# Transformer block with two attention branches, bidirectional state-space scan and gated MLP

A Trainium2 kernel in Tile, and a series of changes to it. Each change is traced through the code, then its result is given.

The kernel first records every operation in a `Plan`, with its engine, a priority key, an estimated duration and the earlier operations whose tile regions it touches. `Plan.run` plays this list through a model of the engines and slots, collects an `order`, and only then calls each `o.fn()` to emit the instruction, making a tile at its first use. Most weights arrive by DMA in chunks through `wchunk`, are split into a high and a low part, and are multiplied with three matmuls per term in `mm3`, accumulating in PSUM banks. Attention, convolution, scan, merge, output projection and MLP follow each other as phases set by `ph`, which overlap where their operands allow. The semaphores between engines and the reuse of slots are generated from the emitted accesses.

## The inputs

The reference program's inputs, by name, type and shape:

~~~text
x: float32 [1, 512, 1024]
c: float32 [1, 1024]
ctx: float32 [1, 256, 1024]
c_ctx: float32 [1024]
w_mod: float32 [1, 1024, 6144]
b_mod: float32 [1, 6144]
norm1: float32 [1, 1024]
norm2: float32 [1, 1024]
w_in: float32 [1, 1024, 7200]
a_sink: float32 [1, 8]
ssm_conv_w: float32 [1, 3, 1536]
ssm_conv_b: float32 [1, 1536]
ssm_A_log: float32 [1, 2, 16]
ssm_dt_bias: float32 [1, 2, 16]
ssm_D: float32 [1, 16]
ssm_norm: float32 [1, 1024]
c_q_norm: float32 [1, 64]
c_k_norm: float32 [1, 64]
w_oa: float32 [1, 512, 1024]
w_ob: float32 [1, 1024, 1024]
w_oc: float32 [1, 512, 1024]
w_out: float32 [1, 1024, 1024]
ffn_w_up: float32 [1, 1024, 2816]
ffn_w_gate: float32 [1, 1024, 2816]
ffn_conv_w: float32 [1, 3, 2816]
ffn_conv_b: float32 [1, 2816]
ffn_w_down: float32 [1, 2816, 1024]
final_norm: float32 [1024]
~~~

## The kernel

This version passes the check below. Parts that the changes do not touch are left out, as marked.

~~~python
import heapq
from bisect import insort as _insort
import numpy as np
import concourse.bass as bass
import concourse.tile as tile
from concourse import mybir
F32 = mybir.dt.float32
F32R = mybir.dt.float32r
AF = mybir.ActivationFunctionType
ALU = mybir.AluOpType
AX = mybir.AxisListType
PSUM = bass.MemoryType.PSUM
DRAM = bass.MemoryType.DRAM
EPS = 1e-6
NEG = -1.0e30
_COLS = {}
_n = 0
for _name, _w in (("cc", 16), ("norm1", 8), ("norm2", 8), ("ssmn", 8), ("bm1", 16), ("bm2", 16),
                  ("xw", 36), ("xb", 12), ("fw", 66), ("fb", 22), ("sel", 2), ("mhalf", 12)):
    _COLS[_name] = (_n, _n + _w)
    _n += _w
NCOLS = _n
_ROWS = {}
# ... lines 24 to 27 left out
NROWS = _n
_MATS = ["ident", "U", "Lo", "SL", "SU", "ones", "mL", "mR"]
KINDS = list(range(12))
def insort(lst, item):
    _insort(lst, item, key=lambda x: x[0])
class _View:
    def __init__(self, t, ops, sh, lo, hi, dtype):
        self.t, self.ops, self.sh, self.lo, self.hi, self.dtype = t, ops, sh, lo, hi, dtype
    @property
    def shape(self):
        return [self.hi - self.lo] + list(self.sh.shape)
    def _then(self, op, sh, lo=None, hi=None, dtype=None):
        return _View(self.t, self.ops + [op], sh, self.lo if lo is None else lo, self.hi if hi is None else hi, dtype or self.dtype)
    def __getitem__(self, key):
        key = key if isinstance(key, tuple) else (key,)
        if self.t.dram:
            return self._then(("get", key), self.sh)
        lo, hi, _ = key[0].indices(self.hi - self.lo)
        return self._then(("get", key), self.sh[key[1:]], self.lo + lo, self.lo + hi)
    def bitcast(self, dt):
        return self._then(("call", "bitcast", (dt,), {}), self.sh, dtype=dt)
    def unsqueeze(self, d):
        return self._then(("call", "unsqueeze", (d,), {}), np.expand_dims(self.sh, d - 1))
    def broadcast_to(self, shape):
        return self._then(("call", "broadcast_to", (shape,), {}), np.broadcast_to(self.sh, shape[1:]))
    def rearrange(self, pat, **kw):
        def side(x):
            out, grp = [], None
            for w in x.replace("(", " ( ").replace(")", " ) ").split():
                if w == "(":
                    grp = []
                elif w == ")":
                    out.append(grp)
                    grp = None
                elif grp is None:
                    out.append([w])
                else:
                    grp.append(w)
            return out[1:]
        if self.t.dram:
            return self._then(("call", "rearrange", (pat,), kw), self.sh)
        l, r = (side(x) for x in pat.split("->"))
        size = dict(kw)
        for n, grp in zip(self.sh.shape, l):
            known = int(np.prod([size[w] for w in grp if w in size]))
            for w in grp:
                if w not in size:
                    size[w] = n // known
        flat = [w for grp in l for w in grp]
        sh = self.sh.reshape([size[w] for w in flat]).transpose([flat.index(w) for grp in r for w in grp])
        sh = sh.reshape([int(np.prod([size[w] for w in grp])) for grp in r])
        return self._then(("call", "rearrange", (pat,), kw), sh)
    def real(self):
        v = self.t.got
        for op in self.ops:
            v = v[op[1]] if op[0] == "get" else getattr(v, op[1])(*op[2], **op[3])
        return v
    def span(self):
        return self.lo, self.hi, int(self.sh.min()), int(self.sh.max())
class _Tile:
    def __init__(self, pool, shape, dt, tag, bufs, name):
        self.pool, self.shape, self.dt, self.tag, self.bufs, self.name = pool, shape, dt, tag, bufs, name
        self.got, self.ops, self.left = None, [], 0
        self.log = []
        self.dram = pool.kw.get("space") == DRAM
    def make(self):
        self.got = self.pool.got.tile(self.shape, self.dt, tag=self.tag, name=self.name, bufs=self.bufs)
class _Pool:
    def __init__(self, kw, cost):
        self.kw, self.got, self.cm, self.tiles = kw, None, None, []
        self.open = self.close = None
class _Op:
    __slots__ = ("eng", "fn", "dur", "key", "deps", "users", "need", "tiles", "first", "ready", "start", "end", "lat", "got", "what")
class Plan:
    def __init__(self, tc):
        self.tc, self.nc = tc, tc.nc
        self.ops, self.prio, self.side, self.lane, self.n = [], 0, 0, "", 0
        self.queue, self.hold = {}, set()
        self.pools, self.lastpool = [], None
        nc = tc.nc
        self.act, self.dve, self.gps, self.pe, self.sp = (_Eng(self, e, n) for e, n in (
            (nc.scalar, "act"), (nc.vector, "dve"), (nc.gpsimd, "pool"), (nc.tensor, "pe"), (nc.sync, "dma")))
    def op(self, eng, fn, dur, reads, writes, lat=0.0, rmw=False):
        o = _Op()
        o.eng, o.fn, o.dur, o.key, o.lat = eng, fn, dur, (self.prio if eng == "pe" else self.side, len(self.ops)), lat
        o.deps, o.users, o.tiles, o.ready, o.start, o.end = set(self.hold), [], set(), 0.0, None, None
        for views, wr in ((reads, False), (writes, True)):
            for v in views:
                t = v.t
                o.tiles.add(t)
                dram = t.dram
                a, b, c, d = v.span()
                if t.pool.kw.get("space") == PSUM:
                    a, b, c, d = 0, 128, c // 512 * 512, d // 512 * 512 + 511
                keep = []
                for (q, w, s) in t.log:
                    hit = s[0] < b and a < s[1] and s[2] <= d and c <= s[3]
                    if dram:
                        hit = w and not wr
                    if hit and (wr or w):
                        o.deps.add(q)
                    if not (hit and wr and not dram and a <= s[0] and s[1] <= b and c <= s[2] and s[3] <= d):
                        keep.append((q, w, s))
                keep.append((o, wr, (a, b, c, d)))
                t.log = keep
        o.deps.discard(o)
        for t in o.tiles:
            o.deps.add(t.pool.open)
            if not t.ops:
                t.q.append(t)
            t.ops.append(o)
        self.ops.append(o)
        return o
    def pool(self, **kw):
        p = _Pool(kw, None)
        def enter():
            p.cm = self.tc.tile_pool(**kw)
            p.got = p.cm.__enter__()
        p.open = self.op("none", enter, 0.0, [], [])
        if self.lastpool:
            p.open.deps.add(self.lastpool)
        self.lastpool = p.open
        return p
    def shut(self, p):
        o = self.op("none", lambda: p.cm.__exit__(None, None, None), 0.0, [], [])
        for t in p.tiles:
            o.deps.update(t.ops)
        o.deps.add(self.lastpool)
        self.lastpool = o
    def tile(self, p, shape, dt, tag, bufs, lane=None):
        self.n += 1
        lane = self.lane if lane is None else lane
        t = _Tile(p, list(shape), dt, tag, p.kw["bufs"] if bufs is None else bufs, f"{tag}_{self.n}")
        p.tiles.append(t)
        t.q = self.queue.setdefault((id(p), tag, lane), [])
        t.lane = (id(p), tag, lane)
        t.cap = CAPS.get((tag, lane), 99)
        t.grp = (id(p), tag) if (tag, lane) in HOLD else None
        return _View(t, [], np.arange(int(np.prod(shape[1:]))).reshape(shape[1:]) if not t.dram else np.zeros(1, int), 0, shape[0], dt)
    def run(self):
# ... lines 168 to 181 left out
        while True:
# ... lines 183 to 225 left out
            while ev and ev[0][0] <= now + 1e-9:
                _, _, kind, o = heapq.heappop(ev)
                if kind == 0:
# ... lines 229 to 235 left out
                    for u in o.users:
# ... lines 237 to 239 left out
                        if u.need == 0:
                            if u.ready <= now + 1e-9:
                                insort(ready[u.eng], (u.key, u))
                            else:
                                seq += 1
                                heapq.heappush(ev, (u.ready, seq, 1, u))
                elif kind == 1:
                    insort(ready[o.eng], (o.key, o))
        if len(order) != len(self.ops):
            held = {}
            for o in self.ops:
                for t in o.tiles:
                    if t.got and t.left:
                        held.setdefault(t.tag, set()).add((t.lane[2], t.name, t.left, tuple(x.key for x in t.ops if x.end is None)[:3]))
            stuck = [(e, o.key, [(t.tag, t.lane[2]) for t in o.tiles if not t.got]) for e, r in ready.items() for _, o in r[:6]]
            raise RuntimeError(f"the plan stops at {len(order)} of {len(self.ops)} at {now}:\n" + "\n".join(map(str, stuck)) + "\n" + "\n".join(
                f"{k}: {v}" for k, v in held.items() if k in {x[0] for q in stuck for x in q[2]}))
        for o in self.ops:
            for t in o.tiles:
                t.got = None
        for o in order:
            for t in sorted(o.tiles, key=lambda t: t.name):
                if t.got is None:
                    t.make()
            o.got = o.fn()
        self.length = now
HOP = {("dve", "dve"): 0.127, ("act", "act"): 0.13, ("pool", "pool"): 0.1, ("pe", "act"): 0.2, ("pe", "dve"): 0.2, ("act", "pe"): 0.27, ("dve", "pe"): 0.26, ("act", "dve"): 0.142, ("dve", "act"): 0.128,
       ("dve", "pool"): 0.155, ("pool", "dve"): 0.07, ("pool", "act"): 0.08, ("dma", "act"): 0.0, ("dma", "dve"): 0.0, ("dma", "pool"): 0.0,
       ("dma", "pe"): 0.0, ("act", "dma"): 1.24, ("dve", "dma"): 1.22}
CAPS = {("b", k): v for k, v in (("pv", 1), ("tp", 2), ("pg", 2), ("pt", 1), ("fg", 2), ("ft", 1), ("chain", 3), ("mod", 1), ("merge", 3), ("yb", 1), ("dt", 1))}
CAPS["raw", "mod"] = 1
HOLD = {("b", k) for k in ("pv", "pg", "fg", "dt", "mod")}
_RATE = {"act": (0.833, 55.0), "dve": (1.042, 69.0), "pool": (1.9, 70.0)}
class _Eng:
    def __init__(self, plan, real, name):
        self._p, self._r, self._n = plan, real, name
    def __getattr__(self, m):
        def call(*args, **kw):
# ... lines 278 to 280 left out
            reads = [a for a in args[1:] if isinstance(a, _View)]
            for k, v in kw.items():
                if isinstance(v, _View):
                    (writes if k == "accum_out" else reads).append(v)
            n = max(int(np.prod(a.shape[1:])) for a in vs)
            lat = 0.0
            if self._n == "pe":
                n = int(np.prod(out.shape[1:]))
                if m == "transpose" or args[1].dtype == F32:
                    dur = 107.0 if m == "transpose" else max(400.0, n * 1.667)
                else:
                    dur = max(100.0, n * 0.4205)
                if not kw.get("start", True):
                    reads.append(out)
            elif self._n == "dma":
                side = out if isinstance(out, _View) else args[1]
                other = args[1] if side is out else out
                n = int(np.prod(side.shape if not (isinstance(side, _View) and side.t.dram) else other.shape))
                dur, lat = n * 4 / 360.0, 2200.0
            else:
                rate, fix = _RATE[self._n]
                if self._n == "dve" and m in ("tensor_scalar", "tensor_copy") and not any(a.t.pool.kw.get("space") == PSUM for a in vs):
                    rate = 0.53
                if self._n == "act":
                    fix += 93.0 * sum(isinstance(v, _View) for v in kw.values())
                if self._n == "dve" and m in ("tensor_scalar", "scalar_tensor_tensor"):
                    fix += 62.0 * sum(isinstance(v, _View) for v in args[2:4 if m == "tensor_scalar" else 3])
                if self._n == "pool" and kw.get("op") == ALU.pow:
                    rate, fix = 165.0, 300.0
                if m == "reciprocal":
# ... lines 311 to 315 left out
            res = lambda a: a.real() if isinstance(a, _View) else a
            def fn():
                return f(*[res(a) for a in args], **{k: res(v) for k, v in kw.items()})
            o = self._p.op(self._n, fn, dur / 1e3, reads, writes, lat / 1e3)
# ... lines 320 to 322 left out
def emit(tc, A, dbg=None):
    P = Plan(tc)
    act, dve, pool, pe, sync = P.act, P.dve, P.gps, P.pe, P.sp
    def T(pl, shape, dt=F32, tag=None, bufs=None, lane=None):
        return P.tile(pl, shape, dt, tag, bufs, lane)
    def DBG(name, ap):
        if dbg is not None and name in dbg:
            sync.dma_start(dbg[name], ap if ap.dtype == F32 else ap.bitcast(F32))
    def split(hi, lo, src, he=None, le=None):
        if he is None or he is act:
            act.activation(hi, src, AF.Copy)
        else:
            he.tensor_copy(hi, src)
        (le or dve).tensor_tensor(lo, src, hi.bitcast(F32), op=ALU.subtract)
    opened = {}
    def openp(name, **kw):
        opened[name] = P.pool(name=name, **kw)
        return opened[name]
    def closep(name):
        P.shut(opened.pop(name))
    def ph(n, lane="", side=None):
        P.prio, P.lane, P.side = n, lane, n if side is None else side
    cst = openp("cst", bufs=1, side="left")
    wp = openp("wp", bufs=3, side="left")
    fil = openp("fil", bufs=5, side="left")
    hp = openp("hp", bufs=1, side="left")
    yp = openp("yp", bufs=1, side="right")
    hcp = openp("hcp", bufs=1, side="right")
    psb = openp("psb", bufs=4, space=PSUM)
    psS = openp("psS", bufs=2, space=PSUM)
    dr = openp("dr", bufs=1, space=DRAM)
    def bank(shape=(128, 512), lane=None):
        return T(psb, list(shape), F32, "b", lane=lane)
    def S2(shape=(128, 1024)):
        return T(psS, list(shape), F32, "S")
    def ftile(shape=(128, 512), dt=F32):
        return T(fil, list(shape), dt, "f")
    def wchunk(src, le=None):
        raw = T(wp, [128, 1024], F32, "raw", bufs=3)
        sync.dma_start(raw, src)
        hi = T(wp, [128, 1024], F32R, "whi")
        lo = T(wp, [128, 1024], F32R, "wlo")
        split(hi, lo, raw, le=le)
        return hi, lo
    cols = T(cst, [128, NCOLS], F32, "cols")
    sync.dma_start(cols, A["cols"])
    mats = T(cst, [128, len(_MATS), 128], F32, "mats")
    sync.dma_start(mats, A["mats"])
    rows = T(cst, [128, NROWS], F32, "rows")
    cs = T(cst, [128, 2, 4, 64], F32, "cs")
    def col(name, i=None, j=None):
        a, b = _COLS[name]
        if i is None:
            return cols[:, a:b]
        return cols[:, a + i:a + (i + 1 if j is None else j)]
    def row(name):
        a, b = _ROWS[name]
        return rows[:, a:b]
    M = {n: mats[:, i, :] for i, n in enumerate(_MATS)}
    ident = M["ident"]
    def rstd(out, ss, n, scale):
        dve.tensor_scalar(out, ss, scale, EPS, op0=ALU.mult, op1=ALU.add)
        pool.tensor_tensor(out, out, col("mhalf", 0, n), op=ALU.pow)
# ... lines 386 to 452 left out
    def tok(tb, k):
        if tb < 4:
            return hh[:, k, tb * 128:(tb + 1) * 128], hl[:, k, tb * 128:(tb + 1) * 128]
        return ch[:, k, (tb - 4) * 128:(tb - 3) * 128], cl[:, k, (tb - 4) * 128:(tb - 3) * 128]
    def mm3(out, sh, sl, mh, ml, start, stop):
        pe.matmul(out, sh, mh, start=start, stop=False)
        pe.matmul(out, sh, ml, start=False, stop=False)
        pe.matmul(out, sl, mh, start=False, stop=stop)
    def gemm_fm(out, ws, mh, ml, n0, n1, start=True, stop=True):
        nk = len(ws)
        for k, (sh, sl) in enumerate(ws):
            mm3(out, sh, sl, mh[:, k, n0:n1], ml[:, k, n0:n1], start and k == 0, stop and k == nk - 1)
    def wk(c, nk=8, off=0):
        return [(c[0][:, off + k * 128:off + (k + 1) * 128], c[1][:, off + k * 128:off + (k + 1) * 128]) for k in range(nk)]
    def gemm_tm(out, chs, tb, width, per):
        for k in range(8):
            c = chs[k // per]
            o = (k % per) * width
            sh, sl = tok(tb, k)
            mm3(out, sh, sl, c[0][:, o:o + width], c[1][:, o:o + width], k == 0, k == 7)
    att = openp("att", bufs=1, side="left")
    def bc(ap, dim, shape):
        return ap.unsqueeze(dim).broadcast_to(shape)
    tabs = T(att, [128, 2, 2, 4, 64], F32, "tabs")
# ... lines 477 to 480 left out
    def rope(dst, src, br, qk, tb, nh):
        n = 2 * nh * 64
        t = [T(att, [128, 512], F32, f"t{i}")[:, 0:n] for i in (1, 2)]
        v4 = lambda x: x.rearrange("p (a h d) -> p a h d", a=2, h=nh)
        for j in range(2):
            tb2 = tabs[:, qk, j, tb:tb + 2] if br == 0 else cs[:, j, tb:tb + 2]
            dve.tensor_tensor(v4(t[j]), v4(src), bc(tb2, 2, [128, 2, nh, 64]), op=ALU.mult)
        d, t1, t2 = (x.rearrange("p (h e d) -> p h e d", e=2, d=32) for x in (dst, t[0], t[1]))
        dve.tensor_tensor(d[:, :, 0], t1[:, :, 0], t2[:, :, 1], op=ALU.subtract)
        dve.tensor_tensor(d[:, :, 1], t1[:, :, 1], t2[:, :, 0], op=ALU.add)
    def headnorm(src, nh2, n):
        sq = T(att, [128, 512], F32, "t1")[:, 0:n]
        act.activation(sq, src, AF.Square)
        s = T(att, [128, 16], F32, "hs", bufs=2)
        dve.reduce_sum(s[:, 0:nh2], sq.rearrange("p (h d) -> p h d", d=64), axis=AX.X)
        rstd(s[:, 0:nh2], s[:, 0:nh2], nh2, 1.0 / 64)
        o = src
        dve.tensor_tensor(o.rearrange("p (h d) -> p h d", d=64), src.rearrange("p (h d) -> p h d", d=64), bc(s[:, 0:nh2], 2, [128, nh2, 64]), op=ALU.mult)
        return o
    def kv_proj(br):
        chs = [wchunk(A["w_kv"][br * 2 + i], pool) for i in range(2)]
        V = T(att, [128, 6, 2, 128], F32R, "V")
# ... lines 503 to 558 left out
    def att_unit(br, u, V, kT, qT, y32):
        for hd in range(4):
            head = u * 4 + hd
            a, b = (slice(0, 64), slice(64, 128)) if hd % 2 == 0 else (slice(64, 128), slice(0, 64))
            for q0 in (0, 2):
                pts = []
                for qb in (q0, q0 + 1):
                    S = S2()
# ... lines 567 to 571 left out
                    else:
# ... lines 573 to 575 left out
                        for kt in range(lo, hi + 1):
                            base[kt] = 512 + (kt - lo) * 128
                        segs = [(256, 512, 512), (512, n1, lo * 128)]
                    for (c0, c1, ko) in segs:
                        for w in range(2):
                            pe.matmul(S[:, c0:c1], q, kT[:, u, w, ko:ko + c1 - c0], start=(w == 0), stop=(w == 1))
                    st = T(att, [128, 4], F32, "st", bufs=8)
                    if br == 1:
                        for kt, m in ((qb - 1, "mL"), (qb + 1, "mR")):
                            if 0 <= kt < 4:
                                sl = S[:, base[kt]:base[kt] + 128]
                                dve.tensor_tensor(sl, sl, M[m], op=ALU.add)
                    dve.reduce_max(st[:, 0:1], S[:, n0:n1], axis=AX.X, negate=True)
                    if br == 1:
                        dve.tensor_scalar(st[:, 0:1], st[:, 0:1], 0.125, nsink[:, head:head + 1], op0=ALU.mult, op1=ALU.min)
                    pt = T(att, [128, 768], F32, "p", bufs=4)
                    act.activation(pt[:, 0:n1 - n0], S[:, n0:n1], AF.Exp, bias=st[:, 0:1], scale=1.0 if br == 0 else 0.125, accum_out=st[:, 1:2])
                    if br == 1:
                        act.activation(st[:, 2:3], row("sink")[:, head:head + 1], AF.Exp, bias=st[:, 0:1])
                        dve.tensor_tensor(st[:, 1:2], st[:, 1:2], st[:, 2:3], op=ALU.add)
                    dve.reciprocal(st[:, 3:4], st[:, 1:2])
                    dve.tensor_scalar(pt[:, 0:n1 - n0], pt[:, 0:n1 - n0], st[:, 3:4], None, op0=ALU.mult)
                    pts.append((pt, {kt: x - n0 for kt, x in base.items()}))
                pv = bank((128, 256), lane="pv")
                groups = [(4, 5), (0, 1), (2, 3)] if br == 0 else [(4, 5), (q0, q0 + 1), (2,) if q0 == 0 else (1,)]
                for gi, kts in enumerate(groups):
                    on = [i for i in range(2) if kts[0] in pts[i][1]]
                    c0, c1 = on[0] * 128, (on[-1] + 1) * 128
                    tp = bank((128, 2, 256), lane="tp")
                    for j, kt in enumerate(kts):
                        for i in on:
                            pt, base = pts[i]
                            pe.transpose(tp[:, j, i * 128:(i + 1) * 128], pt[:, base[kt]:base[kt] + 128], ident)
                    phi = T(att, [128, 2, 256], F32R, "ph", bufs=2)
                    plo = T(att, [128, 2, 256], F32R, "pl", bufs=2)
                    n = len(kts)
                    split(phi[:, 0:n, c0:c1], plo[:, 0:n, c0:c1], tp[:, 0:n, c0:c1])
                    for j, kt in enumerate(kts):
                        for w, pw in enumerate((phi, plo)):
                            last = pe.matmul(pv[:, c0:c1], V[:, kt, u], pw[:, j, c0:c1], start=(gi == 0 and j == 0 and w == 0), stop=(gi == 2 and j == n - 1 and w == 1))
                tm = T(att, [128, 256], F32, "tm")
                act.activation(tm[a], pv[b], AF.Copy)
                dve.tensor_tensor(y32[a, head // 2, q0 * 128:(q0 + 2) * 128], pv[a], tm[a], op=ALU.add)
# ... lines 619 to 625 left out
    def halves(name, n):
        t = T(cst, [128, n], F32, name + "h")
        dve.tensor_scalar(t, col(name), 0.5, None, op0=ALU.mult)
        return t
    xwh, xbh = halves("xw", 36), halves("xb", 12)
    def conv_silu(out, p, w, b, acc):
        n = p.shape[-1]
        act.activation(acc, p, AF.Identity, bias=b, scale=w[1])
        dve.scalar_tensor_tensor(acc[:, 1:n], p[:, 0:n - 1], w[0], acc[:, 1:n], op0=ALU.mult, op1=ALU.add)
        dve.scalar_tensor_tensor(acc[:, 0:n - 1], p[:, 1:n], w[2], acc[:, 0:n - 1], op0=ALU.mult, op1=ALU.add)
        act.activation(out, acc, AF.Tanh)
        dve.scalar_tensor_tensor(out, out, 1.0, acc, op0=ALU.add, op1=ALU.mult)
    def xbc_tile(m):
        c = wchunk(A["w_x"][m], pool)
        w = [xwh[:, m * 3 + j:m * 3 + j + 1] for j in range(3)]
        b = xbh[:, m:m + 1]
        for seg in range(2 if m < 10 else 1):
            n = 512 if seg == 0 else 256
            p = bank((128, n), lane="fg")
            gemm_fm(p, wk(c), hh if seg == 0 else ch, hl if seg == 0 else cl, 0, n)
            acc = ftile((128, n))
            xo = ftile((128, n))
            conv_silu(xo, p, w, b, acc)
            if m >= 8 and seg == 0:
                dst = btc if m < 10 else ctc
                sync.dma_start(dst[m % 2], xo)
            if m < 10:
                nb = n // 128
                pt = bank((128, nb, 128), lane="ft")
                pr, P.prio = P.prio, P.side
                for t in range(nb):
                    pe.transpose(pt[:, t], xo[:, t * 128:(t + 1) * 128], ident)
                P.prio = pr
                xq = ftile((128, nb, 128))
                act.activation(xq, pt, AF.Copy)
                b0 = 0 if seg == 0 else 4
                if m < 8:
                    sync.dma_start(xsc[b0:b0 + nb, :, m * 128:(m + 1) * 128].rearrange("t p c -> p t c"), xq)
                else:
                    sync.dma_start(bsc[b0:b0 + nb, :, (m - 8) * 128:(m - 7) * 128].rearrange("t p c -> p t c"), xq)
# ... lines 666 to 726 left out
    def z_part():
        for n in range(4):
            chs = [wchunk(A["w_z"][n * 2 + i], pool) for i in range(2)]
            for pr in range(2):
                p = bank((128, 2, 256), lane="fg")
                for t in range(2):
                    gemm_tm(p[:, t], chs, pr * 2 + t, 256, 4)
                th = ftile((128, 2, 256))
                act.activation(th, p, AF.Tanh, scale=0.5)
                dve.scalar_tensor_tensor(th, th, 1.0, p, op0=ALU.add, op1=ALU.mult)
                sync.dma_start(zsc[pr * 2:pr * 2 + 2, :, n * 256:(n + 1) * 256].rearrange("t p c -> p t c"), th)
    md2 = T(cst, [128, 16], F32, "md2")
    gsc = T(dr, [2, 128, 1024], F32, "gsc")
    def mod_rest(gi):
        for hf in range(2):
            acc = T(wp, [128, 512], F32, "acc", bufs=1)
            for c4 in range(4):
                raw = T(wp, [128, 1024], F32, "raw", bufs=3)
                sync.dma_start(raw, A["w_m2"][(gi * 2 + hf) * 4 + c4])
                for j in range(2):
                    k = c4 * 2 + j
                    src = raw[:, j * 512:(j + 1) * 512]
                    if k == 0:
                        dve.tensor_scalar(acc, src, sc[:, 0:1], None, op0=ALU.mult)
                    else:
                        dve.scalar_tensor_tensor(acc, src, sc[:, k:k + 1], acc, op0=ALU.mult, op1=ALU.add)
            if gi in (0, 3):
                p = bank()
                br = T(wp, [1, 512], F32, "brow", bufs=1)
                g = 0 if gi == 0 else 1
                sync.dma_start(br, A["b_g"][g * 2 + hf:g * 2 + hf + 1])
                pe.matmul(p, M["ones"], acc, start=True, stop=False)
                pe.matmul(p, M["ones"][0:1], br, start=False, stop=True)
                o = ftile()
                act.activation(o, p, AF.Copy)
                sync.dma_start(gsc[g, :, hf * 512:(hf + 1) * 512], o)
            else:
                p = bank((128, 4))
                for j in range(4):
                    pe.matmul(p[:, j:j + 1], acc[:, j * 128:(j + 1) * 128], M["ones"][:, 0:1], start=True, stop=True)
                o = (gi - 1) * 8 + hf * 4
                dve.tensor_tensor(md2[:, o:o + 4], p, col("bm2", o, o + 4), op=ALU.add)
    ph(1, "proj")
    V, kT = kv_proj(0)
    DBG("kT", kT)
    y32 = [T(yp, [128, 4, 512], F32, n) for n in ("y0", "y1")]
    for u in range(2):
        ph(1, "proj")
        qT = q_proj(0, u)
        ph(2, "chain")
        att_unit(0, u, V, kT, qT, y32[0])
    DBG("yC", y32[0])
    ph(2.9, "dt")
    dt_part()
    ph(3, "fill", 1.9)
    for m in range(12):
        xbc_tile(m)
    ph(4.5, "mod")
    for gi in range(4):
        mod_rest(gi)
    ph(2.5, "proj", 1.8)
    P.hold = {mark[0]}
    V, kT = kv_proj(1)
    P.hold = set()
    for u in range(2):
        ph(2.5, "proj", 1.8)
        qT = q_proj(1, u)
        ph(2.7, "chain")
        att_unit(1, u, V, kT, qT, y32[1])
    DBG("yA", y32[1])
    closep("hcp")
    closep("att")
    ph(4, "fill", 1.95)
    z_part()
    ph(5, "chain")
    ytp = openp("ytp", bufs=1, side="right")
    mp = openp("mp", bufs=1, side="right")
    ssm = openp("ssm", bufs=1, side="left")
    yac = T(ssm, [128, 4, 1024], F32, "yac")
    ss1 = openp("ss1", bufs=1, side="left")
    def v864(t):
        return t.rearrange("p (h d) -> p h d", d=64)
    for g in range(2):
        c32 = T(ss1, [128, 512], F32, "c32")
        sync.dma_start(c32, ctc[g])
        cth = T(ss1, [128, 512], F32R, "cth")
        ctl = T(ss1, [128, 512], F32R, "ctl")
        split(cth, ctl, c32)
        b32 = T(ss1, [128, 6, 128], F32, "b32")
        sync.dma_start(b32, bsc[:, :, g * 128:(g + 1) * 128].rearrange("t p c -> p t c"))
        bh = T(ss1, [128, 6, 128], F32R, "bh")
        bl = T(ss1, [128, 6, 128], F32R, "bl")
        split(bh, bl, b32)
        orders = ([4, 5, 0, 1, 2, 3], [5, 4, 3, 2, 1, 0])
        H = [None, None]
        seen = set()
        for i in range(6):
            for d in range(2):
                c = orders[d][i]
                hs = slice(d * 16 + g * 8, d * 16 + g * 8 + 8)
                if c < 4:
                    Hh = T(ss1, [128, 512], F32R, f"Hh{d}")
                    Hl = T(ss1, [128, 512], F32R, f"Hl{d}")
                    split(Hh, Hl, H[d])
# ... lines 831 to 837 left out
                    else:
                        t = T(ss1, [128, 512], F32, "yt")
                        dve.tensor_tensor(v864(t), v864(py), eb, op=ALU.mult)
                        pool.tensor_tensor(ya, ya, v864(t), op=ALU.add)
                if i == 5:
                    continue
                xg = T(ss1, [128, 512], F32, "xg", bufs=3)
                sync.dma_start(xg, xsc[c, :, g * 512:(g + 1) * 512])
                pool.tensor_tensor(v864(xg), v864(xg), bc(wst[:, c, hs], 2, [128, 8, 64]), op=ALU.mult)
                wh = T(ss1, [128, 512], F32R, "xwh", bufs=2)
                wl = T(ss1, [128, 512], F32R, "xwl", bufs=2)
                split(wh, wl, xg)
                ps = bank()
                mm3(ps, bh[:, c], bl[:, c], wh, wl, True, True)
                if i == 0:
                    H[d] = T(ss1, [128, 512], F32, f"H{d}")
                    act.activation(H[d], ps, AF.Copy)
                else:
                    dve.tensor_tensor(v864(H[d]), v864(H[d]), bc(dec[:, c, hs], 2, [128, 8, 64]), op=ALU.mult)
                    dve.tensor_tensor(H[d], H[d], ps, op=ALU.add)
                if i == 1:
                    DBG(f"H{d}{g}", H[d])
    DBG("yac", yac)
    closep("ss1")
    ss2 = openp("ss2", bufs=1, side="left")
    SLr = T(ss2, [128, 2, 128], F32R, "SLr")
    act.activation(SLr, mats[:, 3:5], AF.Copy)
    ssB = T(cst, [128, 4, 2], F32, "ssB")
    def scan_g(g):
        tm = T(ss2, [128, 512], F32, "c32")
        sync.dma_start(tm, ctc[g])
        cth = T(ss2, [128, 512], F32R, "cth")
        ctl = T(ss2, [128, 512], F32R, "ctl")
        split(cth, ctl, tm)
        tm = T(ss2, [128, 512], F32, "c32")
        sync.dma_start(tm, btc[g])
        bth = T(ss2, [128, 512], F32R, "bth")
        btl = T(ss2, [128, 512], F32R, "btl")
        split(bth, btl, tm)
        for c in range(4):
            cs_ = slice(c * 128, (c + 1) * 128)
            xg = T(ss2, [128, 512], F32, "xg", bufs=2)
            sync.dma_start(xg, xsc[c, :, g * 512:(g + 1) * 512])
            zg = T(ss2, [128, 512], F32, "zg")
            sync.dma_start(zg, zsc[c, :, g * 512:(g + 1) * 512])
            pg = bank((128, 128))
            mm3(pg, bth[:, cs_], btl[:, cs_], cth[:, cs_], ctl[:, cs_], True, True)
            Gf = T(ss2, [128, 128], F32, "Gf", bufs=2)
            Gb = T(ss2, [128, 128], F32, "Gb", bufs=2)
            dve.tensor_tensor(Gf, pg, M["U"], op=ALU.mult)
            dve.tensor_tensor(Gb, pg, M["Lo"], op=ALU.mult)
            pd = S2((128, 8, 128))
            for q in range(2):
                h0 = g * 8 + q * 4
                pseg = bank((128, 4, 128))
                for i, (d, m, s) in enumerate(((0, "U", 0), (1, "Lo", 1))):
                    for j, da in enumerate((dAh, dAl)):
                        st = T(ss2, [128, 4, 128], F32R, "St", bufs=4)
                        pool.tensor_tensor(st, bc(M[m], 1, [128, 4, 128]), bc(da[:, c, d * 16 + h0:d * 16 + h0 + 4].bitcast(F32), 2, [128, 4, 128]), op=ALU.mult)
                        pe.matmul(pseg, SLr[:, s], st, start=(i == 0 and j == 0), stop=(i == 1 and j == 1))
                E = T(ss2, [128, 4, 128], F32, "E")
                act.activation(E, pseg, AF.Exp)
                W = T(ss2, [128, 4, 128], F32, "W")
                W2 = T(ss2, [128, 4, 128], F32, "W2")
                dve.tensor_tensor(W, bc(Gf, 1, [128, 4, 128]), bc(dt[:, c, h0:h0 + 4], 2, [128, 4, 128]), op=ALU.mult)
                pool.tensor_tensor(W2, bc(Gb, 1, [128, 4, 128]), bc(dt[:, c, 16 + h0:20 + h0], 2, [128, 4, 128]), op=ALU.mult)
                dve.tensor_tensor(W, W, W2, op=ALU.add)
                dve.tensor_tensor(W, W, E, op=ALU.mult)
                Mh = T(ss2, [128, 4, 128], F32R, "Mh", bufs=2)
                Ml = T(ss2, [128, 4, 128], F32R, "Ml", bufs=2)
                split(Mh, Ml, W)
                xhl = T(ss2, [128, 4, 128], F32R, "xhl")
                split(xhl[:, :, 0:64], xhl[:, :, 64:128], v864(xg[:, q * 256:(q + 1) * 256]))
                for h in range(4):
                    pe.matmul(pd[:, q * 4 + h], Mh[:, h], xhl[:, h], start=True, stop=False)
                    pe.matmul(pd[:, q * 4 + h], Ml[:, h], xhl[:, h], start=False, stop=True)
            y = yac[:, c, g * 512:(g + 1) * 512]
            pool.tensor_tensor(v864(xg), v864(xg), bc(row("D")[:, g * 8:g * 8 + 8], 2, [128, 8, 64]), op=ALU.mult)
            pool.tensor_tensor(y, y, xg, op=ALU.add)
            dve.tensor_tensor(v864(y), pd[:, :, 0:64], v864(y), op=ALU.add)
            dve.tensor_tensor(v864(y), pd[:, :, 64:128], v864(y), op=ALU.add)
            dve.scalar_tensor_tensor(y, zg, 0.5, y, op0=ALU.mult, op1=ALU.mult)
            act.activation(zg, y, AF.Square, accum_out=ssB[:, c, g:g + 1])
    m32 = T(mp, [128, 8, 512], F32, "m32")
    def merge(br, gi, w, yt, first, nrm=None):
        wc = None
        for m in range(8):
# ... lines 925 to 981 left out
    ph(7, "merge")
    merge(2, 1, "w_ob", yB, False, nrm)
    DBG("m", m32)
    ph(8, "")
    closep("mp")
    closep("ytp")
    closep("yp")
    xp = openp("xp", bufs=1, side="right")
    x2 = T(xp, [128, 4, 1024], F32, "x2")
    h2p = openp("h2p", bufs=1, side="right")
    h2h = T(h2p, [128, 8, 512], F32R, "h2h")
    h2l = T(h2p, [128, 8, 512], F32R, "h2l")
    wo = openp("wo", bufs=1, side="right")
    g1 = T(wo, [128, 1024], F32, "g1")
    sync.dma_start(g1, gsc[0])
    dve.tensor_scalar(g1, g1, 0.5, None, op0=ALU.mult)
    sync.dma_start(x2, A["x"].rearrange("(t p) c -> p t c", p=128))
    a2 = T(cst, [128, 8], F32, "a2")
    dve.scalar_tensor_tensor(a2, md2[:, 8:16], 1.0, col("norm2"), op0=ALU.add, op1=ALU.mult)
    s2 = T(cst, [128, 4], F32, "s2")
    r2 = T(cst, [128, 4], F32, "r2")
    def wo_done(tb, n, p):
        sl = slice(n * 512, (n + 1) * 512)
        t = ftile()
        dve.tensor_tensor(t, p, g1[:, sl], op=ALU.mult)
        dve.tensor_tensor(x2[:, tb, sl], x2[:, tb, sl], t, op=ALU.add)
    for n in range(2):
        chs = [wchunk(A["w_out"][n * 4 + i]) for i in range(2)]
        accs = [bank() for _ in range(4)]
        rest = None
        for tb in range(4):
            for k in range(4):
                c, o = chs[k // 2], (k % 2) * 512
                mm3(accs[tb], mT[0][:, k, tb * 128:(tb + 1) * 128], mT[1][:, k, tb * 128:(tb + 1) * 128], c[0][:, o:o + 512], c[1][:, o:o + 512], k == 0, False)
        rest = [wchunk(A["w_out"][n * 4 + i]) for i in range(2, 4)]
        for tb in range(4):
            for k in range(4, 8):
                c, o = rest[k // 2 - 2], (k % 2) * 512
                mm3(accs[tb], mT[0][:, k, tb * 128:(tb + 1) * 128], mT[1][:, k, tb * 128:(tb + 1) * 128], c[0][:, o:o + 512], c[1][:, o:o + 512], False, k == 7)
            wo_done(tb, n, accs[tb])
    for tb in range(4):
        jk = T(wo, [128, 1024], F32, "jk")
        act.activation(jk, x2[:, tb], AF.Square, accum_out=s2[:, tb:tb + 1])
        rstd(r2[:, tb:tb + 1], s2[:, tb:tb + 1], 1, 1.0 / 1024)
        xn = T(wo, [128, 1024], F32, "xn", bufs=2)
        dve.tensor_scalar(xn, x2[:, tb], r2[:, tb:tb + 1], None, op0=ALU.mult)
        for kq in range(2):
            pt = bank((128, 4, 128))
            for j in range(4):
                k = kq * 4 + j
                pe.transpose(pt[:, j], xn[:, k * 128:(k + 1) * 128], ident)
            t = ftile((128, 4, 128))
            ks = slice(kq * 4, kq * 4 + 4)
            dve.tensor_tensor(t, pt, bc(a2[:, ks], 2, [128, 4, 128]), op=ALU.mult)
            dve.tensor_tensor(t, t, bc(md2[:, ks], 2, [128, 4, 128]), op=ALU.add)
            split(h2h[:, ks, tb * 128:(tb + 1) * 128], h2l[:, ks, tb * 128:(tb + 1) * 128], t)
    DBG("x2", x2)
    DBG("h2", h2h)
    closep("wo")
    closep("mw")
    closep("hp")
    ap = openp("ap", bufs=1, side="left")
    ah = T(ap, [128, 22, 512], F32R, "ah")
    al = T(ap, [128, 22, 512], F32R, "al")
    fwh, fbh = halves("fw", 66), halves("fb", 22)
    for f in range(22):
        pu = bank()
        cu = wk(wchunk(A["w_up"][f]))
        pgt = bank()
        cg = wk(wchunk(A["w_gate"][f]))
        if f < 3:
            for hf in range(2):
                gemm_fm(pu[:, hf * 256:(hf + 1) * 256], cu, h2h, h2l, hf * 256, (hf + 1) * 256)
                gemm_fm(pgt[:, hf * 256:(hf + 1) * 256], cg, h2h, h2l, hf * 256, (hf + 1) * 256)
        else:
            gemm_fm(pu, cu, h2h, h2l, 0, 512)
# ... lines 1058 to 1070 left out
    r3 = T(cst, [128, 4], F32, "r3")
    def down_mm(p, tb, c, fs, first, last):
        for i, f in enumerate(fs):
            mm3(p, ah[:, f, tb * 128:(tb + 1) * 128], al[:, f, tb * 128:(tb + 1) * 128], c[0][:, i * 512:(i + 1) * 512], c[1][:, i * 512:(i + 1) * 512], first and i == 0, last and i == len(fs) - 1)
    def down_done(tb, n, p):
        sl = slice(n * 512, (n + 1) * 512)
        t = ftile()
        dve.tensor_tensor(t, p, g2[:, sl], op=ALU.mult)
        dve.tensor_tensor(x2[:, tb, sl], x2[:, tb, sl], t, op=ALU.add)
        jk = ftile()
        act.activation(jk, x2[:, tb, sl], AF.Square, accum_out=s3[:, tb, n:n + 1])
# ... lines 1082 to 1105 left out
def lay_out(x, c, ctx, c_ctx, w_mod, b_mod, norm1, norm2, w_in, a_sink, ssm_conv_w, ssm_conv_b, ssm_A_log, ssm_dt_bias,
# ... lines 1107 to 1110 left out
    def fm(w):
        K, N = w.shape
        return ctgs(w.reshape(K // 128, 128, N // 128, 128).transpose(2, 1, 0, 3)).reshape(N // 128, 128, K)
    def tm(w, width):
        K, N = w.shape
        kk = 1024 // width
        v = w.reshape(K // 128 // kk, kk, 128, N // width, width).transpose(3, 0, 2, 1, 4)
        return ctgs(v).reshape(-1, 128, 1024)
    W = np.asarray(w_in)[0]
    perm = np.concatenate([np.arange(0, 64, 2), np.arange(1, 64, 2)])
    def heads(w):
        K, N = w.shape
        return w.reshape(K, N // 64, 64)[:, :, perm].reshape(K, N)
# ... lines 1124 to 1127 left out
    A = {}
# ... lines 1129 to 1151 left out
    def put(name, v):
        a, b = _COLS[name]
        cols[:v.shape[0], a:b] = v
# ... lines 1155 to 1173 left out
    A["cs"] = ctgs(np.tile(np.stack([np.cos(ang), np.sin(ang)]).astype(f32), 2).reshape(2, 4, 128, 64).transpose(2, 0, 1, 3))
# ... lines 1175 to 1181 left out
def kernel(**inputs):
    import concourse.bacc as _bacc
    from concourse.bass_utils import run_bass_kernel_spmd as _run
    A = lay_out(**{k: np.asarray(v) for k, v in inputs.items()})
    nc = _bacc.Bacc("TRN2", target_bir_lowering=False, num_devices=1)
    arrays, args = {}, {}
    for name, a in A.items():
        arrays[f"in_{name}"] = a
        args[name] = nc.dram_tensor(f"in_{name}", a.shape, mybir.dt.from_np(a.dtype), kind="ExternalInput").ap()
    args["out"] = nc.dram_tensor("out_0", (512, 1024), F32, kind="ExternalOutput").ap()
# ... lines 1192 to 1196 left out
~~~

## The check

Each version is built for the chip and then run in the instruction-level simulator with its race detector on. The run must end, and the outputs must be finite and agree with the reference within bounds. A version can fail by a data race (a PSUM bank conflict among them), a semaphore race, a deadlock, NaN or inf, wrong values, a read of memory that it has not written, or a refusal by the build. The simulator fills memory that was never written with NaN and refuses most reads of bytes that still belong to an earlier tile. Tile gives a tile its slot at its first write; tiles of one tag take their slots in the order in which the code first writes them, while other ready work may be reordered; a deadlock over slots is found when the kernel is built.

## Change 1, to the kernel above

~~~diff
--- before.py
+++ after.py
@@ -257,11 +257,17 @@
         for o in self.ops:
             for t in o.tiles:
                 t.got = None
+        last = {}
         for o in order:
             for t in sorted(o.tiles, key=lambda t: t.name):
                 if t.got is None:
                     t.make()
             o.got = o.fn()
+            if o.eng != "none":
+                q = last.get(o.eng)
+                if q is not None:
+                    self.tc.add_manual_dep(o.got.ins, q.got.ins.name, mybir.DependencyInfo(mybir.DependencyClass.NoSync, mybir.DependencyReason.DATA), reason="order")
+                last[o.eng] = o
         self.length = now
 HOP = {("dve", "dve"): 0.127, ("act", "act"): 0.13, ("pool", "pool"): 0.1, ("pe", "act"): 0.2, ("pe", "dve"): 0.2, ("act", "pe"): 0.27, ("dve", "pe"): 0.26, ("act", "dve"): 0.142, ("dve", "act"): 0.128,
        ("dve", "pool"): 0.155, ("pool", "dve"): 0.07, ("pool", "act"): 0.08, ("dma", "act"): 0.0, ("dma", "dve"): 0.0, ("dma", "pool"): 0.0,
~~~

The change records, for every operation the plan emits, a NoSync edge between its instruction and the one emitted just before it on the same engine. Two things are to be checked: whether the argument order in `add_manual_dep` makes `o.got.ins` follow `q.got.ins`, and whether these per-engine chains form no cycle with the data and slot dependencies of the tiles.

In the emission loop `o` is the operation whose `o.fn()` has just run, and `q = last.get(o.eng)` is the one emitted before it on the same engine. An ordering edge runs from the instruction that is held back to the one it follows. `add_manual_dep(o.got.ins, q.got.ins.name, ...)` therefore makes the later emission follow the earlier one. Pool openings and closings have `eng` "none", and the `if` keeps them out of the chains.

Each chain edge thus points backward in `order`. Data dependencies do too, because an access is compared with accesses already traced. Slots are part of the plan: a tile with `t.got` and `t.left` counts as a holder, a ready operation whose tile is `not t.got` is listed as stuck, and `run` raises unless `order` contains every operation. A first write is therefore emitted after the uses of the tile whose slot it takes.

Edges that all point backward in one list close no circle; the first unissued operation in `order` can always go.

Verdict: it passes the check.

Result: the version passed the check.

## Change 2, to the kernel above

This one passes the check and is taken as given; a later change starts from it.

~~~diff
--- before.py
+++ after.py
@@ -340,8 +340,9 @@
         return opened[name]
     def closep(name):
         P.shut(opened.pop(name))
-    def ph(n, lane="", side=None):
+    def ph(n, lane="", side=None, dma=None):
         P.prio, P.lane, P.side = n, lane, n if side is None else side
+        P.dma = P.side if dma is None else dma
     cst = openp("cst", bufs=1, side="left")
     wp = openp("wp", bufs=3, side="left")
     fil = openp("fil", bufs=5, side="left")
@@ -360,8 +361,8 @@
     def wchunk(src, le=None):
         raw = T(wp, [128, 1024], F32, "raw", bufs=3)
         sync.dma_start(raw, src)
-        hi = T(wp, [128, 1024], F32R, "whi")
-        lo = T(wp, [128, 1024], F32R, "wlo")
+        hi = T(wp, [128, 1024], F32R, "whi", bufs=3)
+        lo = T(wp, [128, 1024], F32R, "wlo", bufs=3)
         split(hi, lo, raw, le=le)
         return hi, lo
     cols = T(cst, [128, NCOLS], F32, "cols")
~~~

## Change 3, on top of change 2

~~~diff
--- before.py
+++ after.py
@@ -101,7 +101,7 @@
 class Plan:
     def __init__(self, tc):
         self.tc, self.nc = tc, tc.nc
-        self.ops, self.prio, self.side, self.lane, self.n = [], 0, 0, "", 0
+        self.ops, self.prio, self.side, self.dma, self.lane, self.n = [], 0, 0, 0, "", 0
         self.queue, self.hold = {}, set()
         self.pools, self.lastpool = [], None
         nc = tc.nc
@@ -109,7 +109,7 @@
             (nc.scalar, "act"), (nc.vector, "dve"), (nc.gpsimd, "pool"), (nc.tensor, "pe"), (nc.sync, "dma")))
     def op(self, eng, fn, dur, reads, writes, lat=0.0, rmw=False):
         o = _Op()
-        o.eng, o.fn, o.dur, o.key, o.lat = eng, fn, dur, (self.prio if eng == "pe" else self.side, len(self.ops)), lat
+        o.eng, o.fn, o.dur, o.key, o.lat = eng, fn, dur, ({"pe": self.prio, "dma": self.dma}.get(eng, self.side), len(self.ops)), lat
         o.deps, o.users, o.tiles, o.ready, o.start, o.end = set(self.hold), [], set(), 0.0, None, None
         for views, wr in ((reads, False), (writes, True)):
             for v in views:
@@ -257,13 +257,19 @@
         for o in self.ops:
             for t in o.tiles:
                 t.got = None
+        last = {}
         for o in order:
             for t in sorted(o.tiles, key=lambda t: t.name):
                 if t.got is None:
                     t.make()
             o.got = o.fn()
+            if o.eng != "none":
+                q = last.get(o.eng)
+                if q is not None:
+                    self.tc.add_manual_dep(o.got.ins, q.got.ins.name, mybir.DependencyInfo(mybir.DependencyClass.NoSync, mybir.DependencyReason.DATA), reason="order")
+                last[o.eng] = o
         self.length = now
-HOP = {("dve", "dve"): 0.127, ("act", "act"): 0.13, ("pool", "pool"): 0.1, ("pe", "act"): 0.2, ("pe", "dve"): 0.2, ("act", "pe"): 0.27, ("dve", "pe"): 0.26, ("act", "dve"): 0.142, ("dve", "act"): 0.128,
+HOP = {("dve", "dve"): 0.127, ("act", "act"): 0.13, ("pool", "pool"): 0.1, ("pe", "act"): 0.2, ("pe", "dve"): 0.2, ("act", "pe"): 0.27, ("dve", "pe"): 0.2, ("act", "dve"): 0.142, ("dve", "act"): 0.128,
        ("dve", "pool"): 0.155, ("pool", "dve"): 0.07, ("pool", "act"): 0.08, ("dma", "act"): 0.0, ("dma", "dve"): 0.0, ("dma", "pool"): 0.0,
        ("dma", "pe"): 0.0, ("act", "dma"): 1.24, ("dve", "dma"): 1.22}
 CAPS = {("b", k): v for k, v in (("pv", 1), ("tp", 2), ("pg", 2), ("pt", 1), ("fg", 2), ("ft", 1), ("chain", 3), ("mod", 1), ("merge", 3), ("yb", 1), ("dt", 1))}
@@ -287,9 +293,9 @@
             if self._n == "pe":
                 n = int(np.prod(out.shape[1:]))
                 if m == "transpose" or args[1].dtype == F32:
-                    dur = 107.0 if m == "transpose" else max(400.0, n * 1.667)
+                    dur = 109.0 if m == "transpose" else max(400.0, n * 1.667)
                 else:
-                    dur = max(100.0, n * 0.4205)
+                    dur = max(105.0, n * 0.4167 + 2.5)
                 if not kw.get("start", True):
                     reads.append(out)
             elif self._n == "dma":
@@ -595,7 +601,10 @@
                         act.activation(st[:, 2:3], row("sink")[:, head:head + 1], AF.Exp, bias=st[:, 0:1])
                         dve.tensor_tensor(st[:, 1:2], st[:, 1:2], st[:, 2:3], op=ALU.add)
                     dve.reciprocal(st[:, 3:4], st[:, 1:2])
-                    dve.tensor_scalar(pt[:, 0:n1 - n0], pt[:, 0:n1 - n0], st[:, 3:4], None, op0=ALU.mult)
+                    if qb % 2:
+                        act.activation(pt[:, 0:n1 - n0], pt[:, 0:n1 - n0], AF.Copy, scale=st[:, 3:4])
+                    else:
+                        dve.tensor_scalar(pt[:, 0:n1 - n0], pt[:, 0:n1 - n0], st[:, 3:4], None, op0=ALU.mult)
                     pts.append((pt, {kt: x - n0 for kt, x in base.items()}))
                 pv = bank((128, 256), lane="pv")
                 groups = [(4, 5), (0, 1), (2, 3)] if br == 0 else [(4, 5), (q0, q0 + 1), (2,) if q0 == 0 else (1,)]
@@ -782,7 +791,7 @@
     ph(3, "fill", 1.9)
     for m in range(12):
         xbc_tile(m)
-    ph(4.5, "mod")
+    ph(4.5, "mod", 4.5, 1.85)
     for gi in range(4):
         mod_rest(gi)
     ph(2.5, "proj", 1.8)
@@ -808,7 +817,7 @@
     def v864(t):
         return t.rearrange("p (h d) -> p h d", d=64)
     for g in range(2):
-        c32 = T(ss1, [128, 512], F32, "c32")
+        c32 = T(ss1, [128, 512], F32, "yt")
         sync.dma_start(c32, ctc[g])
         cth = T(ss1, [128, 512], F32R, "cth")
         ctl = T(ss1, [128, 512], F32R, "ctl")
@@ -854,7 +863,7 @@
                     H[d] = T(ss1, [128, 512], F32, f"H{d}")
                     act.activation(H[d], ps, AF.Copy)
                 else:
-                    dve.tensor_tensor(v864(H[d]), v864(H[d]), bc(dec[:, c, hs], 2, [128, 8, 64]), op=ALU.mult)
+                    pool.tensor_tensor(v864(H[d]), v864(H[d]), bc(dec[:, c, hs], 2, [128, 8, 64]), op=ALU.mult)
                     dve.tensor_tensor(H[d], H[d], ps, op=ALU.add)
                 if i == 1:
                     DBG(f"H{d}{g}", H[d])
@@ -865,12 +874,12 @@
     act.activation(SLr, mats[:, 3:5], AF.Copy)
     ssB = T(cst, [128, 4, 2], F32, "ssB")
     def scan_g(g):
-        tm = T(ss2, [128, 512], F32, "c32")
+        tm = T(ss2, [128, 512], F32, "E")
         sync.dma_start(tm, ctc[g])
         cth = T(ss2, [128, 512], F32R, "cth")
         ctl = T(ss2, [128, 512], F32R, "ctl")
         split(cth, ctl, tm)
-        tm = T(ss2, [128, 512], F32, "c32")
+        tm = T(ss2, [128, 512], F32, "E")
         sync.dma_start(tm, btc[g])
         bth = T(ss2, [128, 512], F32R, "bth")
         btl = T(ss2, [128, 512], F32R, "btl")
@@ -901,7 +910,8 @@
                 W = T(ss2, [128, 4, 128], F32, "W")
                 W2 = T(ss2, [128, 4, 128], F32, "W2")
                 dve.tensor_tensor(W, bc(Gf, 1, [128, 4, 128]), bc(dt[:, c, h0:h0 + 4], 2, [128, 4, 128]), op=ALU.mult)
-                pool.tensor_tensor(W2, bc(Gb, 1, [128, 4, 128]), bc(dt[:, c, 16 + h0:20 + h0], 2, [128, 4, 128]), op=ALU.mult)
+                for h in range(4):
+                    act.activation(W2[:, h], Gb, AF.Copy, scale=dt[:, c, 16 + h0 + h:17 + h0 + h])
                 dve.tensor_tensor(W, W, W2, op=ALU.add)
                 dve.tensor_tensor(W, W, E, op=ALU.mult)
                 Mh = T(ss2, [128, 4, 128], F32R, "Mh", bufs=2)
~~~

The change pins per-engine order with NoSync edges, gives DMAs their own priority, retunes costs, moves some elementwise work between engines and merges the `c32` tags into `yt` and `E`. Two things are to be checked: whether the pinned order, with `mod` loads at 1.85, leaves no cycle with slot waits, and whether each tile sharing `yt` or `E` is fully read before its successor's first write.

Each chain edge goes from `o.got.ins` to the earlier emission `q.got.ins`. `self.dma` starts at 0 in `Plan.__init__` and supplies the DMAs' sort key, as in `insort(ready[u.eng], (u.key, u))`, reached when `u.need == 0`. The value 1.85 sorts mod loads between proj's 1.8 and fill's 1.9 and drops no dependency. A mod `raw` tile is freed by two DVE products into `acc`, which need no further weight chunk, and the one `acc` slot is freed by matmuls with `M["ones"]`, which need none either. All edges stay backward in `order`, so no circle closes.

In `ss1`, `split(cth, ctl, c32)` reads the `yt` slot before the scan's first `t`, and each `t` is read by `pool.tensor_tensor(ya, ya, v864(t), op=ALU.add)` before the next one. In `ss2`, each `tm` is read by its `split`, and each `E` by `dve.tensor_tensor(W, W, E, op=ALU.mult)`, before the tag's next tile. All are 2048 bytes per partition, and the release waits for those readers.

The four `W2[:, h]` writes use columns `16 + h0` to `19 + h0`, the same scalars as the replaced product; `H[d]` lies in SBUF, which `pool` can reach.

Verdict: it passes the check.

Result: the version passed the check.

## Change 4, on top of change 3

~~~diff
--- before.py
+++ after.py
@@ -1011,26 +1011,7 @@
     dve.scalar_tensor_tensor(a2, md2[:, 8:16], 1.0, col("norm2"), op0=ALU.add, op1=ALU.mult)
     s2 = T(cst, [128, 4], F32, "s2")
     r2 = T(cst, [128, 4], F32, "r2")
-    def wo_done(tb, n, p):
-        sl = slice(n * 512, (n + 1) * 512)
-        t = ftile()
-        dve.tensor_tensor(t, p, g1[:, sl], op=ALU.mult)
-        dve.tensor_tensor(x2[:, tb, sl], x2[:, tb, sl], t, op=ALU.add)
-    for n in range(2):
-        chs = [wchunk(A["w_out"][n * 4 + i]) for i in range(2)]
-        accs = [bank() for _ in range(4)]
-        rest = None
-        for tb in range(4):
-            for k in range(4):
-                c, o = chs[k // 2], (k % 2) * 512
-                mm3(accs[tb], mT[0][:, k, tb * 128:(tb + 1) * 128], mT[1][:, k, tb * 128:(tb + 1) * 128], c[0][:, o:o + 512], c[1][:, o:o + 512], k == 0, False)
-        rest = [wchunk(A["w_out"][n * 4 + i]) for i in range(2, 4)]
-        for tb in range(4):
-            for k in range(4, 8):
-                c, o = rest[k // 2 - 2], (k % 2) * 512
-                mm3(accs[tb], mT[0][:, k, tb * 128:(tb + 1) * 128], mT[1][:, k, tb * 128:(tb + 1) * 128], c[0][:, o:o + 512], c[1][:, o:o + 512], False, k == 7)
-            wo_done(tb, n, accs[tb])
-    for tb in range(4):
+    def norm2(tb):
         jk = T(wo, [128, 1024], F32, "jk")
         act.activation(jk, x2[:, tb], AF.Square, accum_out=s2[:, tb:tb + 1])
         rstd(r2[:, tb:tb + 1], s2[:, tb:tb + 1], 1, 1.0 / 1024)
@@ -1044,8 +1025,37 @@
             t = ftile((128, 4, 128))
             ks = slice(kq * 4, kq * 4 + 4)
             dve.tensor_tensor(t, pt, bc(a2[:, ks], 2, [128, 4, 128]), op=ALU.mult)
-            dve.tensor_tensor(t, t, bc(md2[:, ks], 2, [128, 4, 128]), op=ALU.add)
-            split(h2h[:, ks, tb * 128:(tb + 1) * 128], h2l[:, ks, tb * 128:(tb + 1) * 128], t)
+            pool.tensor_tensor(t, t, bc(md2[:, ks], 2, [128, 4, 128]), op=ALU.add)
+            split(h2h[:, ks, tb * 128:(tb + 1) * 128], h2l[:, ks, tb * 128:(tb + 1) * 128], t, le=(dve, pool)[kq])
+    def wo_done(tb, n, p):
+        sl = slice(n * 512, (n + 1) * 512)
+        t = ftile()
+        dve.tensor_tensor(t, p, g1[:, sl], op=ALU.mult)
+        pool.tensor_tensor(x2[:, tb, sl], x2[:, tb, sl], t, op=ALU.add)
+    def wo_mm(p, tb, chs, k0, k1):
+        for k in range(k0, k1):
+            c, o = chs[(k - k0) // 2], (k % 2) * 512
+            mm3(p, mT[0][:, k, tb * 128:(tb + 1) * 128], mT[1][:, k, tb * 128:(tb + 1) * 128], c[0][:, o:o + 512], c[1][:, o:o + 512], k == 0, k == 7)
+    accs = [bank() for _ in range(4)]
+    for i in range(3):
+        chs = [wchunk(A["w_out"][i])]
+        for tb in range(4):
+            wo_mm(accs[tb], tb, chs, 2 * i, 2 * i + 2)
+    chs = [wchunk(A["w_out"][3])]
+    for tb in range(4):
+        wo_mm(accs[tb], tb, chs, 6, 8)
+        wo_done(tb, 0, accs[tb])
+    accs = [bank() for _ in range(4)]
+    chs = [wchunk(A["w_out"][4])]
+    for tb in range(4):
+        wo_mm(accs[tb], tb, chs, 0, 2)
+    chs = [wchunk(A["w_out"][i]) for i in range(5, 8)]
+    for tb in range(4):
+        wo_mm(accs[tb], tb, chs, 2, 8)
+        wo_done(tb, 1, accs[tb])
+        pr, P.prio = P.prio, P.prio - 0.5
+        norm2(tb)
+        P.prio = pr
     DBG("x2", x2)
     DBG("h2", h2h)
     closep("wo")
~~~

The change splits the `w_out` product into per-chunk steps through `wo_mm`, runs `norm2(tb)` after each finished row block, and moves some additions and subtractions to `pool`. Two things are to be checked: whether the four `psb` slots can always serve `pt` in `norm2` while later `accs` stay open, and whether `wo_mm` pairs each `k` with its own chunk exactly once per accumulator.

The second `accs` are first written by `wo_mm(accs[tb], tb, chs, 0, 2)`, so they hold the four `psb` slots before any `pt`. Finishing one takes `mT`, chunks 5 to 7 and a `fil` tile. Chunk 7 takes its `whi` and `wlo` slots from chunk 4, whose readers all come earlier. `dve.tensor_tensor(t, p, g1[:, sl], op=ALU.mult)` is the last reader of `accs[tb]`, and for `accs[0]` nothing up to it needs a `pt`. `norm2(0)` therefore finds a slot, and one DVE product frees each `pt` again.

With `chs[(k - k0) // 2]`, the single-chunk calls map k = 2i, 2i+1 to chunk i, and 6, 7 to chunk 3. In the second half k = 0, 1 use chunk 4, and k0 = 2 maps 2 to 7 onto chunks 5, 5, 6, 6, 7, 7. Each accumulator gets 8 × 3 matmuls, with one start at k = 0 and one stop at k = 7, in a 2 KiB bank of its own.

The work moved to `pool` touches `x2`, `t`, `md2`, `h2h` and `h2l`, all in SBUF.

Verdict: it passes the check.

Result: the version passed the check.

## Change 5, on top of change 1

~~~diff
--- before.py
+++ after.py
@@ -266,7 +266,7 @@
             if o.eng != "none":
                 q = last.get(o.eng)
                 if q is not None:
-                    self.tc.add_manual_dep(o.got.ins, q.got.ins.name, mybir.DependencyInfo(mybir.DependencyClass.NoSync, mybir.DependencyReason.DATA), reason="order")
+                    self.tc.add_manual_dep(q.got.ins, o.got.ins.name, mybir.DependencyInfo(mybir.DependencyClass.NoSync, mybir.DependencyReason.DATA), reason="order")
                 last[o.eng] = o
         self.length = now
 HOP = {("dve", "dve"): 0.127, ("act", "act"): 0.13, ("pool", "pool"): 0.1, ("pe", "act"): 0.2, ("pe", "dve"): 0.2, ("act", "pe"): 0.27, ("dve", "pe"): 0.26, ("act", "dve"): 0.142, ("dve", "act"): 0.128,
~~~

The change swaps the two instructions passed to `add_manual_dep`, so that the earlier operation `q` is the first argument and the later operation `o` is named second. Two things are to be checked: whether `add_manual_dep` reads its first argument as the instruction that must come first, and whether the resulting edges form no cycle with the data and slot dependencies already recorded.

The call now passes `q.got.ins` first and `o.got.ins.name` second, where `q` was emitted before `o` on the same engine. An ordering edge runs from the instruction that is held back to the one it follows. Each instruction must therefore follow the next one emitted on its engine, the reverse of `order`.

Take the first two matmuls of one `mm3`. A is `pe.matmul(out, sh, mh, start=start, stop=False)`; B is `pe.matmul(out, sh, ml, start=False, stop=False)`. B accumulates into the `out` that A writes, and `reads.append(out)` puts it after A in the plan, so B is emitted later and has a data dependency on A. The reversed chain leads from A through every PE instruction emitted between them to B.

A waits for B along the chain, and B waits for A through `out`: each has at least one predecessor that never issues. A's bank never gets its first write, so free slots do not help. An edge without a semaphore still has to be met when instructions are ordered, so the build finds this circle and stops.

Verdict: it deadlocks.

Result: the version deadlocked.

~~~text
DeadlockException: Deadlock detected!
  line 1198, in kernel: with tile.TileContext(nc) as tc:
~~~
